# A change to a kernel

A Trainium2 kernel in Tile for eight cores. Each change is traced through the code before it is run; then its result is given, and at the end why.

## The inputs

From the reference program:

~~~python
D_MODEL = 2048
BATCH = 1
SEQ = 256
DEPTH = 2
CHUNK = 64
RET_HEADS = 8
RET_HEAD_DIM = D_MODEL // 16
RET_WIDTH = RET_HEADS * RET_HEAD_DIM
LRU_WIDTH = D_MODEL // 2
LRU_GROUPS = 16
LRU_GROUP_DIM = LRU_WIDTH // LRU_GROUPS
CONV_W = 4
LRU_C = 8.0
MIX_WIDTH = RET_WIDTH + LRU_WIDTH
IN_WIDTH = 4 * RET_WIDTH + 2 * LRU_WIDTH
D_FF = ((8 * D_MODEL // 3 + 255) // 256) * 256
ROPE_BASE = 10000.0
EPS = 1e-6
kernel_name = "hybrid_retention_rglru_swiglu"
_drawn_inputs = setup_float32
def setup_float32(seed: int = 0) -> dict:
    key = jax.random.key(0)
    ks = jax.random.split(key, 20)
    f32 = jnp.float32
    def nrm(k, shape, scale):
        return jax.random.normal(k, shape, f32) * scale
    def gain(k, shape):
        return 1.0 + 0.02 * jax.random.normal(k, shape, f32)
    u = jax.random.uniform(ks[13], (DEPTH, LRU_WIDTH), f32, 0.9, 0.999)
    a0 = u ** (1.0 / LRU_C)
    lam = jnp.log(a0) - jnp.log1p(-a0)
    return {
        "x": nrm(ks[0], (BATCH, SEQ, D_MODEL), 1.0),
        "norm1_g": gain(ks[1], (DEPTH, D_MODEL)),
        "w_in": nrm(ks[2], (DEPTH, D_MODEL, IN_WIDTH), D_MODEL ** -0.5),
        "ret_gn_g": gain(ks[3], (DEPTH, RET_WIDTH)),
        "lru_conv_w": nrm(ks[4], (DEPTH, CONV_W, LRU_WIDTH), CONV_W ** -0.5),
        "lru_conv_b": nrm(ks[5], (DEPTH, LRU_WIDTH), 0.01),
        "lru_wa": nrm(ks[6], (DEPTH, LRU_GROUPS, LRU_GROUP_DIM, LRU_GROUP_DIM), LRU_GROUP_DIM ** -0.5),
        "lru_ba": nrm(ks[7], (DEPTH, LRU_WIDTH), 0.01),
        "lru_wx": nrm(ks[8], (DEPTH, LRU_GROUPS, LRU_GROUP_DIM, LRU_GROUP_DIM), LRU_GROUP_DIM ** -0.5),
        "lru_bx": nrm(ks[9], (DEPTH, LRU_WIDTH), 0.01),
        "lru_lambda": lam,
        "lru_norm_g": gain(ks[10], (DEPTH, LRU_WIDTH)),
        "w_out": nrm(ks[11], (DEPTH, MIX_WIDTH, D_MODEL), MIX_WIDTH ** -0.5),
        "norm2_g": gain(ks[12], (DEPTH, D_MODEL)),
        "ffn_w_gate": nrm(ks[14], (DEPTH, D_MODEL, D_FF), D_MODEL ** -0.5),
        "ffn_w_up": nrm(ks[15], (DEPTH, D_MODEL, D_FF), D_MODEL ** -0.5),
        "ffn_w_down": nrm(ks[16], (DEPTH, D_FF, D_MODEL), D_FF ** -0.5),
        "final_g": gain(ks[17], (D_MODEL,)),
    }
def setup_float32(seed=0):
    import zlib
    import numpy as np
    out = dict(_drawn_inputs(seed))
    spreads = {}
    factors = {'ret_gn_g': 5.821,
     'lru_ba': 21.531,
     'lru_bx': 8.0,
     'lru_norm_g': 3.199,
     'norm2_g': 3.268,
     'final_g': 7.986}
    for name, (base, spread) in spreads.items():
        noise = np.random.default_rng([zlib.crc32(name.encode()), seed]).standard_normal(out[name].shape)
        drawn = base * np.exp(spread * noise) if base else spread * noise
        out[name] = __import__('jax').numpy.asarray(drawn.astype(out[name].dtype))
    for name, factor in factors.items():
        out[name] = (out[name] * factor).astype(out[name].dtype)
    return out
def setup_inputs():
    return {k: jnp.asarray(v).astype(jnp.bfloat16) for k, v in setup_float32(0).items()}
~~~

## The kernel

This version passes the check below. Parts that the changes do not touch are left out, as marked.

~~~python
import numpy as np
import concourse.bass as bass
from concourse import mybir
BF = mybir.dt.bfloat16
F32 = mybir.dt.float32
ALU = mybir.AluOpType
ACTF = mybir.ActivationFunctionType
EIGHT = ("core_a", "core_b", "hbm")
EPS = 1e-6
T, TH, D, NS = 256, 128, 2048, 16
FF = 704
def input_shard_spec():
    last2 = (None, EIGHT)
    return {
        "w_out": (None, None, EIGHT),
        "ffn_w_gate": (None, None, EIGHT),
        "ffn_w_up": (None, None, EIGHT),
        "ffn_w_down": (None, None, EIGHT),
        "ret_gn_g": last2,
        "lru_conv_w": (None, None, EIGHT),
        "lru_conv_b": last2,
        "lru_wa": (None, EIGHT, None, None),
# ... lines 23 to 30 left out
def _tables():
# ... lines 32 to 35 left out
    sin = np.concatenate([np.sin(ang), -np.sin(ang)], 0)
    rot = np.stack([cos, sin], 1).astype(np.float32)
    dec = np.zeros((8, 128, 2, 128), np.float64)
    c = np.arange(128)[:, None]
# ... lines 40 to 45 left out
    dec *= dk ** -0.5
    return rot, dec.astype(np.float32).reshape(1024, 2, 128), np.eye(128, dtype=np.float32)
class Eng:
    def __init__(self, eng, key, order):
        self._e, self._k, self._o = eng, key, order
    def __getattr__(self, nm):
        f = getattr(self._e, nm)
        if nm in ("partition_id", "snap", "dma_start"):
            return f
        def call(*a, **k):
            self._o.op(self._k, nm, a, k)
            return f(*a, **k)
        return call
class Order:
    LAT = {"V": 0.127, "A": 0.14, "G": 0.1, "P": 0.2}
# ... lines 61 to 107 left out
    def _start(self, busy, i, ends):
        t, _, pace = self.queue[i]
        return max(busy, t + 1.2, ends[pace] + 1.85 if pace is not None else 0.0)
    def dma_to(self, t):
        while self.head < len(self.queue):
            s = self._start(self.busy, self.head, self.ends)
            if s >= t:
                break
            self.busy = s + self.queue[self.head][1]
            self.ends[self.head] = self.busy
            self.landed[self.head] = self.busy + 1.75
            self.head += 1
    def sent(self, src, dst, dur):
        t = max(self.free["G"], self.ready.get(src.tensor.name, self.now)) + 0.45
        self.free["G"] = t
        self.dma_to(t + 0.2)
        self.busy = max(self.busy, t) + dur
        self.ready[dst.tensor.name] = self.busy + 0.35
        return self.busy + 0.35
    def arrival(self, i):
        self.dma_to(self.now)
        b = self.busy
        ends = self.ends
        for k in range(self.head, i + 1):
            b = self._start(b, k, ends) + self.queue[k][1]
            ends[k] = b
            self.landed[k] = b + 1.75
        return self.landed[i]
    def until_landed(self, i):
        while self.arrival(i) > self.now:
            t = min([self.arrival(i)] + [self._wake(c) for c in self.chains])
            self.idle(t)
            self.due()
    def fire(self, ev, dt=0.0):
        self.at[ev] = self.step
    def fire_at(self, ev, t):
        self.at[ev] = t
    def spawn(self, gen, dt=0.0):
        self.chains.append([self.now + dt, gen, self.now + dt])
    def _wake(self, c):
        return max(c[2], self.at.get(c[0], 1e9)) if isinstance(c[0], str) else c[0]
# ... lines 149 to 165 left out
    def until(self, ev):
        self.due()
        while self.at.get(ev, 1e9) > self.now:
            t = min([self.at.get(ev, 1e9)] + [self._wake(c) for c in self.chains])
            assert t < 1e8, ev
            self.idle(t)
            self.due()
    def idle(self, t):
        while t - self.now > 0.45 and self.now > 14:
            self.warm(max(1, min(8, int((t - self.now - 0.2) / 0.07))))
        self.now = max(t, self.now)
    def run(self, gen):
        for _ in gen:
            self.due()
    def drain(self):
        while self.chains:
            self.idle(max(self.now, min(self._wake(c) for c in self.chains)))
            self.due()
def kernel(tc, ins, outs):
    nc = tc.nc
    SP = nc.sync
    sch = Order(None)
    V, A, G, PE = (Eng(e, k, sch) for e, k in ((nc.vector, "V"), (nc.scalar, "A"), (nc.gpsimd, "G"), (nc.tensor, "P")))
# ... lines 189 to 194 left out
    AX = mybir.AxisListType
    I32 = mybir.dt.int32
    def bc(ap, n):
        return ap.unsqueeze(1).to_broadcast([ap.shape[0], n, ap.shape[1]])
    def bcl(ap, n):
        return ap.unsqueeze(2).to_broadcast([ap.shape[0], ap.shape[1], n])
    with (
        tc.sbuf_pool(name="const", bufs=1) as cp,
# ... lines 203 to 208 left out
    ):
        def psum(shape, dt=F32, pool=pp):
            t = pool.tile([128, 512], F32, name="ps")
            n = int(np.prod(shape[1:]))
            ap = t[:]
            if dt != F32:
                ap = ap.bitcast(dt)
            ap = ap[: shape[0], :n]
            if len(shape) == 3:
                ap = ap.rearrange("p (a b) -> p a b", a=shape[1])
            return ap
        def cpsum(shape, dt=F32):
            return psum(shape, dt, pcp)
        def work(shape, dt, name, bufs=None):
            return sp.tile(shape, dt, name=name, **({"bufs": bufs} if bufs else {}))
        xbuf = [[xp.tile([128, 8, 128 + 2 * c], BF, name=f"xbuf{h}_{c}") for c in range(2)] for h in range(2)]
        rbuf = [xp.tile([128, 8, TH], BF, name=f"rbuf{h}") for h in range(2)]
        lbuf = [xp.tile([128, 8, TH], BF, name=f"lbuf{h}") for h in range(2)]
        pbuf = [xp.tile([128, 8, TH], BF, name=f"pbuf{h}") for h in range(2)]
        hbuf = [[xp.tile([128, 8, (256, 256, 128)[g]], BF, name=f"hbuf{h}_{g}") for g in range(3)] for h in range(2)]
        qbuf = [xp.tile([128, 4, TH], BF, name=f"qbuf{h}") for h in range(2)]
        fbuf = xp.tile([128, 8, 2], BF, name="fbuf")
        sbuf = [xp.tile([128, 8, 2], BF, name=f"sbuf{h}") for h in range(2)]
        psend = [xp.tile([128, 8, TH], BF, name=f"psend{h}") for h in range(2)]
        xt = [xp.tile([128, D], BF, name=f"xt{h}")[:] for h in range(2)]
        ots = [hbuf[0][0], hbuf[0][1]]
        win = [wp.tile([128, NS, 256], BF, name=f"win{j}") for j in range(3)]
        wout = wp.tile([128, NS, 256], BF, name="wout")
        ta = wp.tile([128, NS, 768], BF, name="wgu_a")
        tu = wp.tile([128, NS, 256], BF, name="wgu_u")
        tg = wp.tile([128, NS, 384], BF, name="wgu_g")
        FOFF = [0, 128, 320, 448, 576]
        wdn = [wp.tile([128, D], BF, name=f"wdn{k}") for k in range(5)]
        wdq = wp.tile([128, 4, 256], BF, name="wdq")
# ... lines 243 to 245 left out
        SYNC = mybir.DependencyInfo(mybir.DependencyClass.Sync, mybir.DependencyReason.DATA)
        stream = []
        keys = {}
        def load(out_ap, in_ap, key=None, more=False):
            i = SP.dma_start(out=out_ap, in_=in_ap)
            n = 2 * int(np.prod(out_ap.shape)) * (1 if out_ap.dtype == BF else 2)
            depth = 4 if n < 240000 or len(stream) < 14 else 3
            if len(stream) >= depth:
                tc.add_manual_dep(i.ins, stream[-depth][0].name, SYNC, reason="pace")
            pace = stream[-depth][1] if len(stream) >= depth else None
            if not more:
                stream.append((i.ins, len(sch.queue)))
            keys[key] = len(sch.queue)
            sch.queue.append([sch.now, n / 331e3, pace])
        shared = [t[:] for t in (*xbuf[0], *xbuf[1], *rbuf, *lbuf, *pbuf, *hbuf[0], *hbuf[1], *qbuf, fbuf, *sbuf)]
        with tc.collective(replica_groups=[list(range(8))], shared_outs=shared, sems=50) as cc:
            sem_it = iter(cc.sems)
            def send(dst, src):
                sem = next(sem_it)
                inc = cc.remote_dma_broadcast_einops(dst, src, remote_sem=sem, repeat="R p f -> S p R f")
                cc.wait_inc(sem, inc, acquire=[dst])
                return sch.sent(src, dst, 8 * 2 * int(np.prod(src.shape)) / 360e3)
            def send_half(dst, src):
                sem = next(sem_it)
                inc = cc.remote_dma_broadcast_einops(
                    dst, src, remote_sem=sem, repeat="R (a b) f -> S (R b) a f", sizes={"a": 4}
                )
                cc.wait_inc(sem, inc, acquire=[dst])
                return sch.sent(src, dst, 8 * 2 * int(np.prod(src.shape)) / 360e3)
            def send_a2a(dst, src):
                sem = next(sem_it)
                inc = cc.remote_dma_broadcast_einops(dst, src, remote_sem=sem, rearrange="R P S F -> S P R F")
                cc.wait_inc(sem, inc, acquire=[dst])
                return sch.sent(src, dst, 2 * int(np.prod(src.shape)) / 360e3)
            xv = x[0].rearrange("(h p) d -> p h d", p=128)
            junk = wdn[0][:]
            def load_x(h):
                for q in range(2):
                    load(xt[h][:, q * 1024 : (q + 1) * 1024], xv[:, h, q * 1024 : (q + 1) * 1024], f"x{h}")
            load_x(0)
            eye = cp.tile([128, 128], F32, name="eye")
            A.dma_start(out=eye[:], in_=eye_d[:, :])
            g1r = cp.tile([16, 128], BF, name="g1r")
            A.dma_start(out=g1r[:], in_=ins["norm1_g"][0].rearrange("(s p) -> s p", p=128))
            tiny = cp.tile([128, 1], F32, name="tiny")
# ... lines 291 to 302 left out
            for nm, e, p in (("v", V, pidv), ("g", G, pidg), ("a", A, pida)):
                rsl[nm] = [e.snap(((p >> 1) + (4 - j)) & 3) for j in range(3)]
            rv_, rg_, ra_ = rsl["v"], rsl["g"], rsl["a"]
            def load_win(l, j):
                W = ins["w_in"][l].rearrange("(s p) c -> p s c", p=128)
                for sl in S4:
                    load(win[j][:, sl], W[:, sl, bass.ds(wcol[j], 256)], f"win{l}{j}")
            def load_wout(l):
                W = ins["w_out"][l].rearrange("(s p) c -> p s c", p=128)
                for sl in S4:
                    load(wout[:, sl], W[:, sl], f"wout{l}")
            def load_gu(l, part):
                Wg = ins["ffn_w_gate"][l].rearrange("(s p) c -> p s c", p=128)
                Wu = ins["ffn_w_up"][l].rearrange("(s p) c -> p s c", p=128)
                for sl in S4 if part == 0 else S2:
                    if part == 0:
                        load(ta[:, sl, 0:320], Wg[:, sl, 0:320])
                        load(tu[:, sl], Wu[:, sl, 0:256], f"gu{l}0")
                    else:
                        load(tg[:, sl], Wg[:, sl, 320:704])
                        load(ta[:, sl, 320:768], Wu[:, sl, 256:704], f"gu{l}1")
                        keys[f"gu{l}1_{sl.start // 2}"] = keys[f"gu{l}1"]
            def load_dn(l):
                W = ins["ffn_w_down"][l].rearrange("(r f) c -> f r c", r=8)
                for k in range(5):
                    for q in range(2):
                        r = slice(q * 4, q * 4 + 4)
                        load(wdn[k][:].rearrange("p (r f) -> p r f", r=8)[:, r], W[FOFF[k] : FOFF[k] + 128, r], f"dn{l}{k // 2}")
                        r = k * 2 + q
                        if r < 8:
                            load(wdq[r * 16 : r * 16 + 16], W[256:320, r].rearrange("(a b) c -> b a c", a=4), more=True)
# ... lines 334 to 336 left out
            rot = cp.tile([128, 2, T], F32, name="rot")
            load(rot[:], rot_d[:, :, :])
            load_x(1)
            dec = cp.tile([128, 2, 128], F32, name="dec")
# ... lines 341 to 344 left out
            fg = cp.tile([128, 256], BF, name="fg")
            eyeb = cp.tile([128, 128], BF, name="eyeb")
            V.tensor_copy(eyeb[:], eye[:])
            swb = cp.tile([128, 128], BF, name="swb")
            V.tensor_copy(swb[:, 0:64], eye[:, 64:128])
            V.tensor_copy(swb[:, 64:128], eye[:, 0:64])
            ones = cp.tile([128, 128], F32, name="ones")
            V.memset(ones[:], 1.0)
            zz = cp.tile([1, 512], BF, name="zz")
            V.memset(zz[:], 0.0)
            mhalf = cp.tile([128, 1], F32, name="mhalf")
            V.memset(mhalf[:], -0.5)
            onec = cp.tile([128, 1], BF, name="onec")
            V.memset(onec[:], 1.0)
            g1c = cp.tile([128, 16], F32, name="g1c")
# ... lines 360 to 362 left out
            NR = 26
            prm = cp.tile([NR, 128], BF, name="prm")
            rows = {}
            nrow = 0
            def prow(nm, n, ap):
                nonlocal nrow
                G.dma_start(out=prm[nrow : nrow + n], in_=ap)
                rows[nm] = nrow
                nrow += n
# ... lines 372 to 380 left out
            wax = cp.tile([128, 2, 2, 128], BF, name="wax")
            G.memset(wax[:], 0.0)
            def load_wax():
                yield "q0"
                for j, nm in enumerate(("lru_wa", "lru_wx")):
                    for g in range(2):
                        G.dma_start(
                            out=wax[g * 64 : (g + 1) * 64, :, j, g * 64 : (g + 1) * 64],
                            in_=ins[nm][:, g].rearrange("l i j -> i l j"),
                        )
                sch.free["G"] += 2.4
                sch.fire_at("wax", sch.free["G"] + 2.0)
                G.memset(psend[1][:], 0.0)
            pcol = cp.tile([128, NR], F32, name="pcol")
            cbb = cp.tile([128, 2], BF, name="cbb")
            lf = cp.tile([128, 2], F32, name="lf")
            l1 = cp.tile([128, 2], F32, name="l1")
            ca = cp.tile([128, 2], F32, name="ca")
            cpos = cp.tile([128, 2], F32, name="cpos")
            c2a = cp.tile([128, 2], F32, name="c2a")
            hb_ = cp.tile([128, 4], F32, name="hb_")
            hgn = cp.tile([128, 2], F32, name="hgn")
            hng = cp.tile([128, 2], F32, name="hng")
            cwd = cp.tile([128, 2, 4, 128], BF, name="cwd")
            wg = cp.tile([128, 2, 2, 4, 128], BF, name="wg")
            def col(nm, i=0, n=1):
                r = rows[nm] + i
                return pcol[:, r : r + n]
            def late_consts():
# ... lines 410 to 419 left out
                V.tensor_scalar(hgn[:], col("gn", 0, 2), 0.5, None, ALU.mult)
                V.tensor_scalar(hng[:], col("ng", 0, 2), 0.25, None, ALU.mult)
                yield "wax"
                pb = cpsum([128, 4])
                for l in range(2):
                    for j in range(2):
                        PE.matmul(pb[:, j * 2 + l : j * 2 + l + 1], wax[:, l, j], cbb[:, l : l + 1], start=True, stop=True)
                for j in range(2):
                    V.tensor_tensor(wg[:, 0, j], bc(wax[:, 0, j], 4), bcl(col("cw", 0, 4), 128), ALU.mult)
                yield
                V.tensor_tensor(hb_[:], pb, col("ba", 0, 4), ALU.add)
                V.tensor_scalar(hb_[:], hb_[:], 0.5, None, ALU.mult)
                V.tensor_scalar(l1[:], col("lam", 0, 2), -1.0, 0.0, ALU.mult, ALU.max)
                V.tensor_tensor(l1[:], l1[:], lf[:], ALU.add)
                V.tensor_scalar(ca[:], l1[:], -4.0, None, ALU.mult)
                V.tensor_scalar(cpos[:], l1[:], 4.0, None, ALU.mult)
                V.tensor_scalar(c2a[:], l1[:], -8.0, None, ALU.mult)
                G.tensor_tensor(cwd[:, 0], bc(eye[:], 4), bcl(col("cw", 0, 4), 128), ALU.mult)
                yield 45.0
                for j in range(2):
                    G.tensor_tensor(wg[:, 1, j], bc(wax[:, 1, j], 4), bcl(col("cw", 4, 4), 128), ALU.mult)
                G.tensor_tensor(cwd[:, 1], bc(eye[:], 4), bcl(col("cw", 4, 4), 128), ALU.mult)
            def warm(n):
                p = cpsum([128, 128])
                for _ in range(n):
                    PE.matmul(p, eyeb[:], eyeb[:], start=True, stop=True)
            sch.warm = warm
            def first(costs):
                return min(costs, key=lambda k: max(sch.free[k], sch.step) + costs[k])
            def copy(dst, src, pool=False):
                n = int(np.prod(dst.shape[1:]))
                c = {"V": n / 960 + 0.07, "A": n / 1200 + 0.1}
                if pool:
                    c["G"] = 0.1 + n / 960
                k = first(c)
                A.copy(dst, src) if k == "A" else (V if k == "V" else G).tensor_copy(dst, src)
            def scale(dst, src, by):
                n = int(np.prod(dst.shape[1:]))
                if first({"V": n / 960 + 0.13, "A": n / 1200 + 0.13}) == "A":
                    A.activation(dst, src, ACTF.Copy, scale=by)
                else:
                    V.tensor_scalar(dst, src, by, None, ALU.mult)
            pide = nc.tensor.partition_id()
            xcol = nc.tensor.snap(pide.with_bounds(min_val=0, max_val=7) * 256)
            rpe = nc.tensor.snap(((pide >> 1) + 3) & 3)
            rst = [None, None]
            rcol = [None, None]
            xtm = [None, None]
            def rsqrt_col(dst, src):
                G.tensor_tensor(dst, src, mhalf[:], ALU.pow)
            def row_of(h, rc, ev):
                dg = work([128, 128], F32, "dg", bufs=2)
                V.tensor_scalar(dg[:], eye[:], rc[:], None, ALU.mult)
                yield
                p = cpsum([128, 128])
                PE.matmul(p, ones[:], dg[:], start=True, stop=True)
                yield
                r = work([128, TH], F32, "rst", bufs=4)
                copy(r[:], p)
                rst[h] = r
                sch.fire(ev, 0.3)
            def col_of(buf):
                ss = work([128, 1], F32, "ss", bufs=2)
                rc = work([128, 1], F32, "rc", bufs=4)
                V.tensor_reduce(ss[:], buf, AX.XY, ALU.add)
                yield
                rsqrt_col(rc[:], ss[:])
                yield
                return rc
            def rstd_chain(h, ev, after=None):
                if after:
                    yield after
                rc = yield from col_of(xbuf[h][1][:, :, 128:129])
                yield from row_of(h, rc, ev)
            def stat(dst, src):
                V.tensor_scalar(dst, src, EPS / 8, None, ALU.add)
            def load_x0(h):
                ss = work([128, 1], F32, "ss", bufs=2)
                sq4 = work([128, 4], F32, "sq4", bufs=2)
                for q in range(4):
                    qs = slice(q * 512, (q + 1) * 512)
                    A.activation(junk[:, qs], xt[h][:, qs], ACTF.Square, scale=D**-0.5, accum_out=sq4[:, q : q + 1])
                    p = psum([128, 4, 128], BF)
                    for i in range(4):
                        s = q * 4 + i
                        PE.transpose(p[:, i], xt[h][:, s * 128 : (s + 1) * 128], eyeb[:])
                    V.tensor_tensor(x0T[h][:, q * 4 : q * 4 + 4], p, bcl(g1c[:, q * 4 : q * 4 + 4], TH), ALU.mult)
                    yield 0.62 if h else None
                sch.fire(f"x0{h}")
                rc = work([128, 1], F32, "rc", bufs=4)
                V.tensor_reduce(ss[:], sq4[:], AX.X, ALU.add)
                V.tensor_scalar(ss[:], ss[:], EPS, None, ALU.add)
                sch.free["G"] = max(sch.free["G"], 7.0)
                rsqrt_col(rc[:], ss[:])
                sch.fire(f"q{h}")
                yield
                yield from row_of(h, rc, f"r0{h}")
            def xT(l, h):
                if l == 0:
                    return [(s, x0T[h][:, s]) for s in range(NS)]
                return [(2 * r + c, xbuf[h][c][:, r, 0:TH]) for c in range(2) for r in range(8)]
            def stage_in(l, h, js=(0, 1, 2)):
                if l > 0 and 0 in js:
                    sch.spawn(rstd_chain(h, f"r{l}{h}", f"x{l}{h}"), 0.0 if h else 0.7)
                if (l, h) == (1, 1):
                    ps = [psum([128, 2, TH]) for _ in range(3)]
                    for p in ps:
                        PE.matmul(p, zz[:, 0:128], zz[:, 0:256], start=True, stop=False)
                    for c in range(2):
                        if c:
                            sch.until(f"x{l}{h}")
                        for j in range(3):
                            for e in range(2):
                                for i, (s, xs) in enumerate(xT(l, h)[8 * c : 8 * c + 8]):
                                    w = win[j][:, s, e * 128 : (e + 1) * 128]
                                    PE.matmul(ps[j][:, e], w, xs, start=False, stop=c == 1 and e == 1 and i == 7)
                                    if i % 4 == 3:
                                        yield
                            if c:
                                sch.spawn(in_evac(l, h, j, ps[j]), 0.25)
                    return
                for j in js:
                    if h == 0:
                        sch.until_landed(keys[f"win{l}{j}"] - (2 if l == 0 else 0))
                    p = psum([128, 2, TH])
                    for e in range(2):
                        for i, (s, xs) in enumerate(xT(l, h)):
                            PE.matmul(p[:, e], win[j][:, s, e * 128 : (e + 1) * 128], xs, start=i == 0, stop=i == NS - 1)
                            if i % 4 == 3:
                                yield
                    sch.spawn(in_evac(l, h, j, p), 0.25)
            def in_evac(l, h, j, p):
                yield f"r{l}{h}"
                V.tensor_tensor(psend[h][:, bass.ds(pslot[j], 2)], p, bc(rst[h][:], 2), ALU.mult)
                yield
                if j == 2:
                    sch.fire_at(f"p{l}{h}", send_a2a(pbuf[h][:], psend[h][:]))
                    sch.spawn(lru_chain(l, h))
                    sch.spawn(ret_chain(l, h))
            def slot(h, r, half, j):
                return pbuf[h][:, bass.ds(r[j] + half * 4, 1)].squeeze(1)
            hist = work([128, 2, 3], BF, "hist")
            kT = [None, None]
            vS = [None, None]
            hst = [None, None]
            def lru_chain(l, h):
                yield f"p{l}{h}"
                if (l, h) == (0, 1):
                    yield "y00 made"
                xs = pbuf[h][:, bass.ds(rpe + 4, 1)].squeeze(1)
                p12 = cpsum([128, 2, TH])
                pg = [cpsum([128, TH]), p12[:, 0], p12[:, 1]]
                for i in range(3):
                    for j in (3, 2, 1, 0):
                        w = wg[:, l, i, j] if i < 2 else cwd[:, l, j]
                        PE.matmul(pg[i][:, 3 - j : TH], w, xs[:, 0 : TH - 3 + j], start=j == 3, stop=j == 0 and h == 0)
                    if h == 1:
                        for j in (2, 1, 0):
                            w = wg[:, l, i, j] if i < 2 else cwd[:, l, j]
                            PE.matmul(pg[i][:, 0 : 3 - j], w, hist[:, l, j:3], start=False, stop=j == 0)
                yield
                th = work([128, 2, TH], F32, "th", bufs=2)
                A.activation(th[:, 0], pg[0], ACTF.Tanh, bias=hb_[:, l : l + 1], scale=0.5)
                sd = {}
                yield
                z = work([128, TH], F32, "a2")
                tl = work([128, TH], F32, "tl")
                A.activation(z[:], th[:, 0], ACTF.Exp, bias=c2a[:, l : l + 1], scale=c2a[:, l : l + 1])
                A.activation(tl[:], th[:, 0], ACTF.Tanh, bias=cpos[:, l : l + 1], scale=cpos[:, l : l + 1])
                sch.spawn(lru_side(l, h, pg, th, sd))
                yield
                V.scalar_tensor_tensor(z[:], z[:], 1.0, tl[:], ALU.add, ALU.mult)
                yield
                y_ = work([128, TH], F32, "sq_y")
                t_ = work([128, TH], F32, "sq_t")
                w_ = work([128, TH], F32, "sq_w")
                V.tensor_scalar(y_[:].bitcast(I32), z[:].bitcast(I32), -0.5, float(0x5F3759DF), ALU.mult, ALU.add)
                yield
                V.tensor_tensor(t_[:], y_[:], z[:], ALU.mult)
                yield
                V.tensor_tensor(w_[:], t_[:], y_[:], ALU.mult)
                yield
                V.tensor_scalar(y_[:], w_[:], 0.375, -1.25, ALU.mult, ALU.add)
                yield f"g{l}{h}"
                gx, av = sd["gx"], sd["av"]
                V.tensor_tensor(t_[:], t_[:], gx[:], ALU.mult)
                V.tensor_tensor(w_[:], y_[:], w_[:], ALU.mult)
                yield
                V.scalar_tensor_tensor(gx[:], w_[:], 1.875, t_[:], ALU.add, ALU.mult)
                yield
                hs = work([128, TH], F32, "hs", bufs=2)
                init = 0.0 if h == 0 else hst[0][:, TH - 1 : TH]
                V.tensor_tensor_scan(hs[:], av[:], gx[:], init, ALU.mult, ALU.add)
                hst[h] = hs
                yield f"u{l}{h}"
                u = sd["u"]
                pay = work([128, TH], BF, "lpay", bufs=2)
                yy = work([128, TH], F32, "yy")
                V.tensor_tensor(yy[:], u[:], hs[:], ALU.mult)
                yield
                sq = work([128, TH], BF, "sqm")
                A.activation(sq[:], yy[:], ACTF.Square, scale=0.25 / 32.0)
                V.tensor_scalar(pay[:], yy[:], hng[:, l : l + 1], None, ALU.mult)
                yield
                sch.fire_at(f"m{l}{h}", send(lbuf[h][:], pay[:]))
                pq = cpsum([128, 1])
                PE.matmul(pq, sq[:], onec[:], start=True, stop=True)
                yield
                st = work([128, 2], BF, "lst", bufs=2)
                V.memset(st[:, 1:2], 0.0)
                stat(st[:, 0:1], pq)
                yield
                sch.fire_at(f"w{l}{h}", send(sbuf[h][:], st[:]))
            def lru_side(l, h, pg, th, sd):
                yield ("A",)
                A.activation(th[:, 1], pg[1], ACTF.Tanh, bias=hb_[:, 2 + l : 3 + l], scale=0.5)
                xc = work([128, TH], F32, "xc")
                A.activation(xc[:], pg[2], ACTF.Identity, bias=col("cb", l))
                yield ("A",)
                gx = sd["gx"] = work([128, TH], F32, "gx")
                V.scalar_tensor_tensor(gx[:], th[:, 1], 1.0, xc[:], ALU.add, ALU.mult)
                av = sd["av"] = work([128, TH], F32, "av")
                A.activation(av[:], th[:, 0], ACTF.Exp, bias=ca[:, l : l + 1], scale=ca[:, l : l + 1])
                sch.fire(f"g{l}{h}")
                if h == 0:
                    G.tensor_copy(hist[:, l], slot(h, rg_, 1, 1)[:, TH - 3 : TH])
                ys = work([128, TH], F32, "ys", bufs=2)
                G.tensor_copy(ys[:], slot(h, rg_, 1, 2))
                yield
                u = sd["u"] = work([128, TH], F32, "u", bufs=2)
                A.activation(u[:], ys[:], ACTF.Square)
                yield
                G.tensor_scalar(u[:], u[:], 0.044715, 1.0, ALU.mult, ALU.add)
                G.tensor_tensor(u[:], u[:], ys[:], ALU.mult)
                yield
                A.activation(u[:], u[:], ACTF.Tanh, scale=0.7978845608028654)
                yield
                V.scalar_tensor_tensor(u[:], u[:], 1.0, ys[:], ALU.add, ALU.mult)
                sch.fire(f"u{l}{h}")
            def ret_chain(l, h):
                yield f"p{l}{h}"
                if (l, h) == (0, 1):
                    yield "y00 made"
                o0 = h * TH
                qk = work([128, 2, TH], BF, "qk", bufs=3)
                t2 = [work([128, 2, TH], BF, f"rt{i}") for i in range(2)]
                for i in range(2):
                    qs = slot(h, rv_, 0, i).unsqueeze(1).to_broadcast([128, 2, TH])
                    V.tensor_tensor(t2[i][:], qs, rot[:, :, o0 : o0 + TH], ALU.mult)
                vf = work([128, TH], BF, "vf")
                A.copy(vf[:], slot(h, ra_, 0, 2))
                yield
                pqk = cpsum([128, 2, TH])
                for i in range(2):
                    PE.matmul(pqk[:, i], eyeb[:], t2[i][:, 0], start=True, stop=False)
                    PE.matmul(pqk[:, i], swb[:], t2[i][:, 1], start=False, stop=True)
                pv = cpsum([128, 128], BF)
                PE.transpose(pv, vf[:], eyeb[:])
                yield
                copy(qk[:], pqk)
                kT[h] = qk
                v = work([128, 128], BF, "v", bufs=3)
                copy(v[:], pv)
                vS[h] = v
                yield
                nk = h + 1
                psc = cpsum([128, nk, TH])
                PE.matmul(psc[:, 0], qk[:, 1], qk[:, 0], start=True, stop=True)
                if h == 1:
                    PE.matmul(psc[:, 1], kT[0][:, 1], qk[:, 0], start=True, stop=True)
                yield
                gf = work([128, TH], F32, "gf", bufs=2)
                A.copy(gf[:], slot(h, ra_, 1, 0))
                tg = work([128, TH], F32, "tg", bufs=2)
                A.activation(tg[:], gf[:], ACTF.Tanh, scale=0.5)
                sc = work([128, 2, TH], BF, "sc")
                V.tensor_tensor(sc[:, 0:nk], psc, dec[:, 0:nk], ALU.mult)
                yield
                po = cpsum([128, 128])
                PE.matmul(po, sc[:, 0], v[:], start=True, stop=h == 0)
                if h == 1:
                    PE.matmul(po, sc[:, 1], vS[0][:], start=False, stop=True)
                yield
                bs = work([128, 6], F32, "bs")
                mv = work([128, 2], F32, "mv")
                V.bn_stats(bs[:], po)
                yield
                V.bn_aggr(mv[:], bs[:])
                yield
                V.tensor_scalar(mv[:, 1:2], mv[:, 1:2], EPS, None, ALU.add)
                V.scalar_tensor_tensor(tg[:], tg[:], 1.0, gf[:], ALU.add, ALU.mult)
                yield
                rv = work([128, 1], F32, "rv", bufs=2)
                rsqrt_col(rv[:], mv[:, 1:2])
                yield
                on = work([128, 128], BF, "on")
                V.tensor_scalar(on[:], po, mv[:, 0:1], rv[:], ALU.subtract, ALU.mult)
                yield
                pt = cpsum([128, 128], BF)
                PE.transpose(pt, on[:], eyeb[:])
                yield
                pay = work([128, TH], BF, "rpay", bufs=2)
                V.scalar_tensor_tensor(pay[:], pt, hgn[:, l : l + 1], tg[:], ALU.mult, ALU.mult)
                yield
                t = send(rbuf[h][:], pay[:])
                sch.spawn(wo_base(l, h), t - sch.now)
            wot = [None, None]
            def wo_base(l, h):
                while sch.arrival(keys[f"wout{l}"]) > sch.now:
                    yield sch.arrival(keys[f"wout{l}"]) - sch.now + 0.01
                p = psum([128, 256], pool=pwp)
                for c in range(2):
                    cs = slice(c * 128, (c + 1) * 128)
                    if l == 0:
                        PE.matmul(p[:, cs], eyeb[:], xt[h][:, bass.ds(xcol + c * 128, 128)], start=True, stop=False)
                    for rr in range(8):
                        PE.matmul(p[:, cs], rbuf[h][:, rr], wout[:, rr, cs], start=l == 1 and rr == 0, stop=rr == 7)
                sch.spawn(wo_lru(l, h))
                yield
                t = work([128, 256], F32, "wot", bufs=2)
                if l == 0:
                    copy(t[:], p)
                else:
                    V.tensor_tensor(t[:], p, xtm[h][:], ALU.add)
                wot[h] = t
                sch.fire(f"b{l}{h}", 0.3)
            def wo_lru(l, h):
                yield f"m{l}{h}"
                sch.spawn(wo_col(l, h))
                p = psum([128, 256], pool=pwp if (l, h) == (1, 0) else pp)
                for rr in range(8):
                    PE.matmul(p, lbuf[h][:, rr, 0:TH], wout[:, 8 + rr], start=rr == 0, stop=rr == 7)
                sch.spawn(wo_evac(l, h, p), 0.2)
                if (l, h) == (0, 1):
                    load_wout(1)
            def wo_col(l, h):
                yield f"w{l}{h}"
                rcol[h] = yield from col_of(sbuf[h][:, :, 0:1])
                sch.fire(f"c{l}{h}")
            def wo_evac(l, h, p):
                yield f"b{l}{h}"
                yield f"c{l}{h}"
                xn = work([128, 256], F32, f"xtm{h}", bufs=2)
                xtm[h] = xn
                xss = work([128, 2], F32, "xss", bufs=2)
                for c in range(2):
                    cs = slice(c * 128, (c + 1) * 128)
                    V.scalar_tensor_tensor(xn[:, cs], p[:, cs], rcol[h][:], wot[h][:, cs], ALU.mult, ALU.add)
                    sch.spawn(publish_half(h, c, xn, xss, col("n2", l * 2 + c), f"y{l}{h}", 0.4), max(0.01, sch.step - sch.now))
                yield
            def publish_half(h, c, xn, xss, gc, ev, early):
                cs = slice(c * 128, (c + 1) * 128)
                jk = work([128, 128], F32, f"xjk{c}")
                pt = cpsum([128, 128])
                PE.transpose(pt, xn[:, cs], eye[:])
                A.activation(jk[:], xn[:, cs], ACTF.Square, scale=D**-0.5, accum_out=xss[:, c : c + 1])
                if c == 0:
                    sch.fire(f"{ev}t")
                yield
                pay = work([128, 128 + 2 * c], BF, f"xpay{c}", bufs=2)
                scale(pay[:, 0:128], pt, gc)
                if c:
                    V.memset(pay[:, 129:130], 0.0)
                    yield f"{ev}t"
                    V.scalar_tensor_tensor(pay[:, 128:129], xss[:, 0:1], EPS / 8, xss[:, 1:2], ALU.add, ALU.add)
                    sch.fire(f"{ev} made")
                yield
                t = send(xbuf[h][c][:], pay[:])
                sch.fire_at(ev if c else f"{ev}a", t - (early if c else 0.0))
            def publish(h, xn, gc, ev):
                pays = [work([128, 128 + 2 * c], BF, f"xpay{c}", bufs=2) for c in range(2)]
                pts = [cpsum([128, 128]) for _ in range(2)]
                for c in range(2):
                    PE.transpose(pts[c], xn[:, c * 128 : (c + 1) * 128], eye[:])
                ss = work([128, 2], F32, "xss", bufs=2)
                jk = work([128, 256], F32, "xjk")
                A.activation(jk[:], xn[:], ACTF.Square, scale=D**-0.5, accum_out=ss[:, 0:1])
                yield
                V.memset(pays[1][:, 129:130], 0.0)
                V.tensor_scalar(pays[0][:], pts[0], gc[:, 0:1], None, ALU.mult)
                scale(pays[1][:, 0:128], pts[1], gc[:, 1:2])
                stat(pays[1][:, 128:129], ss[:, 0:1])
                sch.fire(f"{ev} made")
                yield
                send(xbuf[h][0][:], pays[0][:])
                sch.fire_at(ev, send(xbuf[h][1][:], pays[1][:]) - 0.4)
            def stage_gu(l, h, gi):
                if gi == 0:
                    sch.spawn(rstd_chain(h, f"s{l}{h}"), 0.7)
                if (l, h, gi) == (0, 0, 1):
                    yield from stream_gu(l, h)
                    return
                nt = 2 if gi < 2 else 1
                sch.until_landed(keys[f"gu{l}{min(gi, 1)}"] - (2 if l == 0 else 0))
                p = psum([128, 4, TH])
                xs_ = xT(1, h)
                def mm(o, wt, c):
                    for i, (s, xs) in enumerate(xs_):
                        PE.matmul(o, wt[:, s, c : c + 128], xs, start=i == 0, stop=i == NS - 1)
                        if i % 4 == 3:
                            yield
                for t in range(nt):
                    if gi == 0:
                        yield from mm(p[:, t], ta, t * 128)
                        yield from mm(p[:, nt + t], tu, t * 128)
                    else:
                        yield from mm(p[:, t], tg, ((gi - 1) * 2 + t) * 128)
                        yield from mm(p[:, nt + t], ta, 384 + ((gi - 1) * 2 + t) * 128)
                sch.spawn(glu(l, h, gi, p[:, 0:nt], p[:, nt : 2 * nt]), 0.25)
                if gi == 1:
                    p2 = psum([128, TH])
                    yield from mm(p2, ta, 256)
                    sch.spawn(glu(l, h, 3, p2[0:64], p2[64:128]), 0.25)
            def stream_gu(l, h):
                b1, b2 = (psum([128, 512]) for _ in range(2))
                for b in (b1, b2):
                    PE.matmul(b, zz[:, 0:128], zz[:], start=True, stop=False)
                p, p2 = (b.rearrange("p (t f) -> p t f", t=4) for b in (b1, b2))
                outs_ = [(p[:, 0], tg, 0), (p[:, 2], ta, 384), (p[:, 1], tg, 128), (p[:, 3], ta, 512)]
                outs_ += [(p2[:, 0], ta, 256), (p2[:, 1], tg, 256), (p2[:, 2], ta, 640)]
                xs_ = sorted(xT(1, h), key=lambda t: t[0])
                for q in range(8):
                    sch.until_landed(keys[f"gu{l}1_{q}"])
                    for i, (o, wt, c) in enumerate(outs_):
                        for s, xs in xs_[2 * q : 2 * q + 2]:
                            PE.matmul(o, wt[:, s, c : c + 128], xs, start=False, stop=s == NS - 1 and i in (3, 6))
                        if i % 2:
                            yield
                        if q == 7 and i == 3:
                            sch.spawn(glu(l, h, 1, p[:, 0:2], p[:, 2:4]), 0.25)
                sch.spawn(glu(l, h, 3, p2[0:64, 0], p2[64:128, 0]), 0.25)
                sch.spawn(glu(l, h, 2, p2[:, 1:2], p2[:, 2:3]), 0.25)
            def glu(l, h, gi, pg, pu):
                yield f"s{l}{h}"
                rb = rst[h][:]
                half = gi == 3
                nt = 1 if half else pg.shape[1]
                sh = [64, TH] if half else [128, nt, TH]
                gs, th, us, hv = (work(sh, BF, f"{nm}{gi // 2}", bufs=2) for nm in ("gs", "gth", "us", "hh"))
                V.tensor_tensor(gs[:], pg, rb[0:64] if half else bc(rb, nt), ALU.mult)
                yield
                A.activation(th[:], gs[:], ACTF.Tanh, scale=0.5)
                V.tensor_tensor(us[:], pu, rb[64:128] if half else bc(rb, nt), ALU.mult)
                yield
                V.scalar_tensor_tensor(gs[:], th[:], 1.0, gs[:], ALU.add, ALU.mult)
                yield
                V.tensor_tensor(hv[:], gs[:], us[:], ALU.mult)
                sch.fire(f"h{l}{h}{gi}", 0.35)
                yield
                if half:
                    t = send_half(qbuf[h][:], hv[:])
                else:
                    t = send(hbuf[h][gi][:], hv[:].rearrange("p t f -> p (t f)"))
                sch.fire_at(f"H{l}{h}{gi}", t)
            dnp = [None, None]
            def stage_dn(l, h, g):
                split = h == 1
                if g == 0:
                    if split:
                        dnp[h] = [psum([128, 128], pool=pwp) for _ in range(2)]
                    else:
                        dnp[h] = [psum([128, 256], pool=pwp)]
                sch.until_landed(keys[f"dn{l}{g}"])
                if g < 2:
                    ks = [(hbuf[h][g][:, r, t * 128 : (t + 1) * 128], wdn[2 * g + t][:, r * 256 : (r + 1) * 256]) for t in range(2) for r in range(8)]
                else:
                    ks = [(qbuf[h][:, a], wdq[:, a]) for a in range(4)]
                    ks += [(hbuf[h][2][:, r], wdn[4][:, r * 256 : (r + 1) * 256]) for r in range(8)]
                for c, p in enumerate(dnp[h]):
                    for i, (xs, w) in enumerate(ks):
                        wc = w[:, c * 128 : (c + 1) * 128] if split else w
                        PE.matmul(p, xs, wc, start=g == 0 and i == 0, stop=g == 2 and i == len(ks) - 1)
                        if i % 2:
                            yield
                    if g == 2:
                        if c == 0:
                            xtm_, xtm[h] = xtm[h], work([128, 256], F32, f"xtm{h}", bufs=2)
                            xss = work([128, 2], F32, "xss", bufs=2)
                        if split:
                            sch.spawn(dn_evac(l, h, p, xtm_, xtm[h], xss, c), 0.2)
                        else:
                            sch.spawn(dn_all(l, h, p, xtm_, xtm[h], xss), 0.2)
            def dn_all(l, h, p, xo, xn, xss):
                V.scalar_tensor_tensor(xn[:], p, 0.5, xo[:], ALU.mult, ALU.add)
                yield
                if l == 0:
                    yield from publish(h, xn, col("n1", 0, 2), f"x1{h}")
                    return
                pays = [work([128, 128 + 2 * c], BF, f"fpay{c}", bufs=2) for c in range(2)]
# ... lines 909 to 920 left out
            def dn_evac(l, h, p, xo, xn, xss, c):
                cs = slice(c * 128, (c + 1) * 128)
                V.scalar_tensor_tensor(xn[:, cs], p, 0.5, xo[:, cs], ALU.mult, ALU.add)
                yield
                if l == 0:
# ... lines 926 to 930 left out
                if c == 0:
                    sch.fire(ev)
                pay = work([128, 128], BF, f"fpay1{c}")
                V.tensor_tensor(pay[:], xn[:, cs], fg[:, cs], ALU.mult)
                yield
                send(xbuf[h][c][:] if c == 0 else xbuf[h][c][:, :, 0:128], pay[:])
                if c == 1:
                    yield ev
                    fs = work([128, 2], BF, "fs")
                    V.memset(fs[:, 1:2], 0.0)
                    V.scalar_tensor_tensor(fs[:, 0:1], xss[:, 0:1], EPS / 8, xss[:, 1:2], ALU.add, ALU.add)
                    yield
                    t = send(fbuf[:], fs[:])
# ... lines 944 to 946 left out
            def finish(h, stats):
# ... lines 948 to 962 left out
                for i in (0, 1, 3, 2):
                    d = SP.dma_start(out=ov[:, rs[i]], in_=ot[:, rs[i]])
                    if h == 0:
                        tc.add_manual_dep(d.ins, cc.last_trigger.ins.name, SYNC, reason="after the last exchange")
# ... lines 967 to 985 left out
            with tc.manual_schedule(engines={mybir.EngineType.PE, mybir.EngineType.DVE, mybir.EngineType.Activation, mybir.EngineType.Pool, mybir.EngineType.SP}):
# ... lines 987 to 1005 left out
                while plan:
                    sch.due()
                    ts = [start(st) for st in plan]
                    ok = [i for i, t in enumerate(ts) if t <= sch.now + 0.2]
                    if not ok:
                        t = min(ts + [sch._wake(c) for c in sch.chains])
# ... lines 1012 to 1025 left out
~~~

## The check

Each version is built for the chip and then run in the instruction-level simulator with its race detector on. The run must end, and the outputs must be finite and agree with the reference within bounds. A version can fail by a data race, a semaphore race, a deadlock, NaN or inf, wrong values, a read of memory that it has not written, or a refusal by the build. The simulator fills memory that was never written with NaN and refuses most reads of bytes that still belong to an earlier tile. Tile gives a tile its slot at its first write; tiles of one tag take their slots in the order in which the code first writes them, while other ready work may be reordered; a deadlock over slots is found when the kernel is built. The race detector takes semaphore waits and drains, with what follows from them, as order. Queue order serves between TensorE's matmuls and transposes, except in the row-tile case below; on another engine it does not order a compute instruction's write after an earlier compute instruction's read, whatever the distance. It also counts as data races, when nothing orders them, two engines on one PSUM bank and 32-partition quadrant, reads included; two matmuls from different row tiles of one tiling mode into one bank and quadrant; and two Pool instructions in which different Q7 cores both read or both write the same 16 partitions, the cores being counted from each operand's start partition. A wait on an engine's compute instruction covers its earlier compute instructions. Most reads of SBUF or PSUM bytes last written under another tensor's name are refused, padding included.

## Change 1, to the kernel above

~~~diff
--- before.py
+++ after.py
@@ -616,10 +616,9 @@
                 pay = work([128, TH], BF, "lpay", bufs=2)
                 yy = work([128, TH], F32, "yy")
                 V.tensor_tensor(yy[:], u[:], hs[:], ALU.mult)
-                yield
+                V.tensor_tensor(pay[:], sd["un"][:], hs[:], ALU.mult)
                 sq = work([128, TH], BF, "sqm")
                 A.activation(sq[:], yy[:], ACTF.Square, scale=0.25 / 32.0)
-                V.tensor_scalar(pay[:], yy[:], hng[:, l : l + 1], None, ALU.mult)
                 yield
                 sch.fire_at(f"m{l}{h}", send(lbuf[h][:], pay[:]))
                 pq = cpsum([128, 1])
@@ -654,7 +653,10 @@
                 yield
                 A.activation(u[:], u[:], ACTF.Tanh, scale=0.7978845608028654)
                 yield
-                V.scalar_tensor_tensor(u[:], u[:], 1.0, ys[:], ALU.add, ALU.mult)
+                G.tensor_scalar(u[:], u[:], 1.0, None, ALU.add)
+                G.tensor_tensor(u[:], u[:], ys[:], ALU.mult)
+                un = sd["un"] = work([128, TH], F32, "un", bufs=2)
+                G.tensor_scalar(un[:], u[:], hng[:, l : l + 1], None, ALU.mult)
                 sch.fire(f"u{l}{h}")
             def ret_chain(l, h):
                 yield f"p{l}{h}"
@@ -663,9 +665,9 @@
                 o0 = h * TH
                 qk = work([128, 2, TH], BF, "qk", bufs=3)
                 t2 = [work([128, 2, TH], BF, f"rt{i}") for i in range(2)]
-                for i in range(2):
-                    qs = slot(h, rv_, 0, i).unsqueeze(1).to_broadcast([128, 2, TH])
-                    V.tensor_tensor(t2[i][:], qs, rot[:, :, o0 : o0 + TH], ALU.mult)
+                for i, (E, r) in enumerate(((V, rv_), (G, rg_))):
+                    qs = slot(h, r, 0, i).unsqueeze(1).to_broadcast([128, 2, TH])
+                    E.tensor_tensor(t2[i][:], qs, rot[:, :, o0 : o0 + TH], ALU.mult)
                 vf = work([128, TH], BF, "vf")
                 A.copy(vf[:], slot(h, ra_, 0, 2))
                 yield
@@ -692,6 +694,8 @@
                 A.copy(gf[:], slot(h, ra_, 1, 0))
                 tg = work([128, TH], F32, "tg", bufs=2)
                 A.activation(tg[:], gf[:], ACTF.Tanh, scale=0.5)
+                G.tensor_scalar(tg[:], tg[:], 1.0, None, ALU.add)
+                G.tensor_tensor(tg[:], tg[:], gf[:], ALU.mult)
                 sc = work([128, 2, TH], BF, "sc")
                 V.tensor_tensor(sc[:, 0:nk], psc, dec[:, 0:nk], ALU.mult)
                 yield
@@ -706,11 +710,8 @@
                 yield
                 V.bn_aggr(mv[:], bs[:])
                 yield
-                V.tensor_scalar(mv[:, 1:2], mv[:, 1:2], EPS, None, ALU.add)
-                V.scalar_tensor_tensor(tg[:], tg[:], 1.0, gf[:], ALU.add, ALU.mult)
-                yield
                 rv = work([128, 1], F32, "rv", bufs=2)
-                rsqrt_col(rv[:], mv[:, 1:2])
+                G.tensor_scalar(rv[:], mv[:, 1:2], EPS, -0.5, ALU.add, ALU.pow)
                 yield
                 on = work([128, 128], BF, "on")
                 V.tensor_scalar(on[:], po, mv[:, 0:1], rv[:], ALU.subtract, ALU.mult)
~~~

### Trace

1. The diff, hunk by hunk.
- Hunk 1 (`lru_chain`): `pay` is now `sd["un"] * hs` on VectorE, placed before the Square; one `yield` and the `tensor_scalar` by `hng` go. Touches `lpay`, `yy`, `hs`, `un`.
- Hunk 2 (`lru_side`): `(u+1)*ys` moves from one VectorE op to two GpSimd ops; new tag `un`, [128,128] F32, bufs=2, written by GpSimd as `u * hng[:, l]`.
- Hunk 3 (`ret_chain`): the rotary product for i=1 moves to GpSimd with `rg_`; touches `pbuf[h]`, `rot`, `rt1`.
- Hunk 4: `(tg+1)*gf` moves to two GpSimd ops right after the Tanh.
- Hunk 5: the EPS add and `rsqrt_col` are fused into `G.tensor_scalar(rv, mv[:, 1:2], EPS, -0.5, ALU.add, ALU.pow)`; one `yield` goes.
No hunk adds a PSUM operand or a semaphore call.

2. Hunk 1, arithmetic. Before: `pay = (u*hs)*hng`. After: `un = u*hng`, `pay = un*hs`. Both are fp32 until the bf16 write, so only rounding order differs. `yy` is still `u*hs` and still feeds `sq` at scale 0.25/32. Values agree.

3. Hunk 1, is `sd["un"]` present when read? `lru_chain` stops at `yield f"u{l}{h}"`. In `lru_side`, `un = sd["un"] = work(...)` and its write come before `sch.fire(f"u{l}{h}")` with no `yield` between. Each `lru_chain` call makes a fresh `sd = {}`, so trips (0,0), (0,1), (1,0), (1,1) each read their own `un`. The write covers `un[:]` in full, 128×128, under the name `un`, and is traced before the read; Tile adds the GpSimd-to-VectorE wait. The removed `yield` carried no hardware wait, only a point where other chains could trace.

4. Hunk 2, slots and space. `un` has two slots: (0,0) slot A, (0,1) slot B, (1,0) reuses A after the VectorE read of trip (0,0), (1,1) reuses B. Layer 1 depends through `send(lbuf...)` on the `pay` of layer 0, so that read is traced long before the third write and no cycle forms. Growth is 2 × 512 = 1024 bytes per partition. The pool lines are left out, so the total cannot be formed.

5. Hunk 2, operands and neighbours. `u`, `ys`, `un`, `hng` are all SBUF, starting at partition 0 over 128 partitions, so GpSimd's ban on PSUM is respected. The Trainium skill, page GPSIMD Engine Reference, warns that consecutive Pool instructions are no barrier between Q7 cores, which bites when one core reads partitions another wrote. Here core k handles partitions 16k to 16k+15 in every operand of all three instructions, and Tile tracks the read-after-write on `u`. `hng` is written by `V.tensor_scalar(hng[:], col("ng", 0, 2), 0.25, ...)` in `late_consts` ahead of `yield "wax"`. `lru_chain` reads `wg` and `hb_`, written after that point, before it spawns `lru_side`, so the earlier read of `hng` still follows its write. The pointer scalar is fp32 [128,1].

6. Hunk 3, is the slot right? `rsl[nm] = [e.snap(((p >> 1) + (4 - j)) & 3) for j in range(3)]` is the same formula per engine, so `rg_[1]` equals `rv_[1]`: for core 0 it is 3, for core 2 it is 0, for core 7 it is 2. `slot(h, rg_, 0, 1)` is therefore the same key slot, inside 0..3, and the register belongs to GpSimd, the engine that now uses it. The definition of `pidg` is left out. `pbuf[h]` is acquired in `send_a2a` by `cc.wait_inc(sem, inc, acquire=[dst])`, traced before `ret_chain` is spawned, which orders the new reader. The operand is bf16 [128,2,128] with a zero step in the middle dimension and `rot` is fp32, all SBUF, partition from dim 0 only. `rt1` is rewritten next trip by GpSimd after the TensorE reads `PE.matmul(pqk[:, i], ..., t2[i]...)`; Tile draws that edge across engines. Is a later send into `pbuf[h]` able to overtake this read? The read feeds `pay`, whose send precedes layer 1's projection on every core, so it is finished first.

7. Hunk 4. Order on the tile: ScalarE writes `tg = tanh(gf/2)`, GpSimd adds 1, GpSimd multiplies by `gf`, VectorE reads it in `scalar_tensor_tensor(pay[:], pt, hgn, tg[:], ...)`. The old line is removed in hunk 5, so the factor is applied once. `gf` and `tg` keep bufs=2, with the last reader of `gf` now earlier than before. Both are SBUF fp32 on partitions 0 to 127. GpSimd's queue also holds the sends; waiting on the Tanh delays them, but the Tanh depends only on `pbuf[h]`, whose send is already traced. No cycle.

8. Hunk 5, data. `V.bn_aggr(mv[:], bs[:])` writes both columns; `mv[:, 1:2]` is the variance, at least 0, so var + 1e-6 is positive and the power −0.5 is finite. `mv[:, 1:2]` has no other reader, so dropping the in-place add changes nothing else. `mv` is reused by the next trip after the GpSimd read, a cross-engine edge that Tile tracks. Mathematically the line equals the old pair.

9. Hunk 5, is the instruction legal? The new form is `tensor_scalar` on GpSimd with `ALU.pow` as second op and an immediate −0.5. Facts from the passing code: the only printed `pow` is `G.tensor_tensor(dst, src, mhalf[:], ALU.pow)` in `rsqrt_col`, and the tile `mhalf`, memset to −0.5, has no other printed use than to supply this exponent as a tensor. Both callers that need EPS first, `load_x0` and the old `ret_chain`, spend a separate `V.tensor_scalar(..., EPS, None, ALU.add)` on a latency-critical chain rather than fuse it. The printed GpSimd `tensor_scalar` uses only `mult` and `add`. So the kernel shows `pow` working in one opcode on this engine, and the change asks for it in another. The Trainium skill, page Trainium Architecture — The Big Picture, states that many POOL opcodes are dispatched to software handlers, so one opcode's support for an ALU op does not carry to another. Which ops GpSimd's `tensor_scalar` accepts, the Trainium skill does not say. The suspicion stays open: no line closes it, and the detour through `mhalf` points to this form being disallowed. It would be met at the build, first for trip (0,0).

10. Trace order. Two `yield`s fewer and more GpSimd work shift the interleaving of chains. `Order.op`, `cost` and `due` are left out. The handovers from h=0 to h=1 in `lru_chain`, `lru_side` and `ret_chain` (`kT[0]`, `vS[0]`, `hst[0]`, `hist`) sit before the removed `yield`s or on untouched lines, and h=1 starts from a later exchange. A slot cycle on the `cpsum` tag is possible but not shown.

11. Weighing. Hunks 1 to 4 keep values, operands and ordering, each closed by a quoted line. Space growth is 1 KiB against an unknown total. The one new operation without support is `ALU.pow` inside `G.tensor_scalar`; if it is disallowed, the refusal is certain on every schedule and precedes any simulation. The evidence is indirect, so a pass remains plausible. The forecast is a refusal by the build at that line.

Verdict before the run: the build refuses it (chance of passing: 38 in 100).

### Result

The version was refused by the build.

~~~text
AssertionError: tensor_scalar on nc.gpsimd: op0=add and op1=pow must each be one of bypass, add, subtract, mult, max, min, is_equal, is_gt, is_ge, is_le, is_lt, the Pool engine's TENSOR_SCALAR op set (neuron-cc: NCC_IXCG966 "Instruction engine check failed (Pool)"; a bit-vector op pair is a Vector-engine-only form there, NCC_IBIR766). not_equal and the bit-vector ops run on nc.vector.tensor_scalar; divide, pow, mod and abs_max on neither engine's tensor_scalar
~~~

## Trying a fix

Step 9 found it. The message's `op0=add and op1=pow` are `ALU.add` and `ALU.pow` of the `rv` line; Pool's TENSOR_SCALAR set lacks pow. A repair must keep both operations on GpSimd: add `EPS` into `rv`, then power through `rsqrt_col`, whose `tensor_tensor` form is already accepted.

~~~diff
--- before.py
+++ after.py
@@ -712,5 +712,6 @@
                 yield
                 rv = work([128, 1], F32, "rv", bufs=2)
-                G.tensor_scalar(rv[:], mv[:, 1:2], EPS, -0.5, ALU.add, ALU.pow)
+                G.tensor_scalar(rv[:], mv[:, 1:2], EPS, None, ALU.add)
+                rsqrt_col(rv[:], rv[:])
                 yield
                 on = work([128, 128], BF, "on")
~~~

The refused pair is gone: `add` is in the listed set and `pow` runs in the form that `load_x0` already uses. Both instructions name the same partitions, so each Q7 core reads only what it wrote, and Tile tracks `rv`. No tile is added. One more GpSimd instruction shifts the modelled times, so a `cpsum` slot cycle, a space overflow from `un`, or a refusal of the `hng` pointer scalar could still show; each looks unlikely. Chance of passing: 85 in 100.

The patched version passed the check.

The run confirms that the build accepts the split form and that the whole version passes in the simulator; the patched version was not run on a chip. The patch cures the fault for the check. It keeps both operations on GpSimd and gives up the fusion into one instruction. The EPS add could also stand on VectorE, as it did before the change, so a repair did not have to keep both operations on GpSimd, as the try says.

## Why change 1 failed

The rule that decides the case comes from the build's message: both ops of a GpSimd `tensor_scalar` must be in the Pool engine's set for that opcode, and VectorE's form takes no `pow` either. Before the change these lines were protected because the add was a `tensor_scalar` of its own and the power went through `rsqrt_col`, a `tensor_tensor` with the exponent in `mhalf`.

On a chip. The build refuses this version, so no program exists and nothing reaches a chip.

The trace in hindsight. Step 9 decided it. It rested on inference from the code, and the message supplies the op set. Step 4 (space) and step 10 (a slot cycle on `cpsum`) rested on left-out lines, step 6 on the unseen `pidg`. Step 11 says too much in two places. Not every point of hunks 1 to 4 was closed by a quoted line, as steps 4 and 6 themselves show. Nor was `pow` the one operation without support in the printed code: before the change no printed GpSimd `tensor_scalar` takes a pointer scalar, as the `un` line does with `hng`. The patched version keeps hunks 1 to 4 and passes, which settles space, the slot choice and the new GpSimd operands for the simulator. It keeps the change's `yield`s but has one GpSimd instruction more, so the failing version's exact trace order is not run.

To carry over. When a change fuses two ops into one `tensor_scalar`, moves an ALU op from `tensor_tensor` to `tensor_scalar`, or moves a `tensor_scalar` to another engine, check both ops against that opcode's op set on that engine: `pow` is accepted by neither GpSimd's nor VectorE's `tensor_scalar`. A constant tile such as `mhalf` that only supplies an exponent is a sign that the immediate form may be unavailable.
